# A change to a kernel

A Trainium2 kernel in Tile for eight cores. Each change is traced through the code before it is run; then its result is given, and at the end why.

## The inputs

From the reference program:

~~~python
D_MODEL = 1024
BATCH = 1
SEQ = 256
DEPTH = 1
HEAD_DIM = 64
FOX_HEADS = 6
DIL_CONFIGS = ((128, 1), (512, 4), (2048, 16))
DIL_HEADS_PER_GROUP = 2
DIL_GROUPS = len(DIL_CONFIGS)
DIL_HEADS = DIL_HEADS_PER_GROUP * DIL_GROUPS
MEM_HEADS = 4
MEM_LEN = 256
FOX_W = FOX_HEADS * HEAD_DIM
DIL_W = DIL_HEADS * HEAD_DIM
MEM_W = MEM_HEADS * HEAD_DIM
N_BRANCHES = 3
QBLK = 128
DBLK = 128
T5_BUCKETS = 32
T5_MAX_EXACT = T5_BUCKETS // 2
T5_MAX_DISTANCE = 2048
N_EXPERTS = 32
TOP_K = 4
D_FF_EXPERT = D_MODEL
SWIGLU_LIMIT = 7.0
SWIGLU_ALPHA = 1.702
EBLK = 128
LN_EPS = 1e-5
DEEPNORM_ALPHA = (2 * DEPTH) ** 0.25
DEEPNORM_BETA = (8 * DEPTH) ** -0.25
OFF_FOX_QKV = 0
OFF_FOX_F = OFF_FOX_QKV + 3 * FOX_W
OFF_DIL_QKV = OFF_FOX_F + FOX_HEADS
OFF_MEM_Q = OFF_DIL_QKV + 3 * DIL_W
OFF_GATES = OFF_MEM_Q + MEM_W
D_IN = OFF_GATES + N_BRANCHES * D_MODEL
kernel_name = 'hybrid_fox_dilated_mem_moe_block'
~~~

The reference program's inputs, by name, type and shape, before any split over the cores:

~~~text
x: bfloat16 [1, 256, 1024]
mem: bfloat16 [1, 256, 1024]
w_in: bfloat16 [1, 1024, 5638]
b_fgate: bfloat16 [1, 6]
t5_bias: bfloat16 [32, 6]
w_mem_kv: bfloat16 [1, 1024, 512]
w_br_fox: bfloat16 [1, 384, 1024]
w_br_dil: bfloat16 [1, 384, 1024]
w_br_mem: bfloat16 [1, 256, 1024]
w_out: bfloat16 [1, 1024, 1024]
ln1_g: bfloat16 [1, 1024]
ln1_b: bfloat16 [1, 1024]
w_router: bfloat16 [1, 1024, 32]
b_router: bfloat16 [1, 32]
w_exp_in: bfloat16 [1, 32, 1024, 2048]
b_exp_in: bfloat16 [1, 32, 2048]
w_exp_out: bfloat16 [1, 32, 1024, 1024]
b_exp_out: bfloat16 [1, 32, 1024]
ln2_g: bfloat16 [1, 1024]
ln2_b: bfloat16 [1, 1024]
~~~

## The kernel

This version passes the check below.

~~~python
import math
import numpy as np
import ml_dtypes
from concourse import bass, mybir
BF = mybir.dt.bfloat16
F32 = mybir.dt.float32
ALU = mybir.AluOpType
ACT = mybir.ActivationFunctionType
AX = mybir.AxisListType
GROUPS = [list(range(8))]
NEG = -1.0e30
ALPHA = 2.0 ** 0.25
C = 64
NOV = 192
TAIL = ((0, 512), (512, 256), (768, 256))
AXES = ("core_a", "core_b", "hbm")
def input_shard_spec():
    return {
        "w_br_fox": (None, None, AXES),
        "w_br_dil": (None, None, AXES),
        "w_br_mem": (None, None, AXES),
        "w_out": (None, AXES, None),
        "w_exp_in": (None, AXES, None, None),
        "b_exp_in": (None, AXES, None),
        "w_exp_out": (None, AXES, None, None),
        "b_exp_out": (None, AXES, None),
    }
def _bucket(dist):
    d = np.asarray(dist, dtype=np.int32)
    nf = np.maximum(d, 16).astype(np.float32)
    large = 16 + (np.log(nf / np.float32(16)) / np.float32(math.log(2048 / 16)) * np.float32(16)).astype(np.int32)
    large = np.minimum(large, 31)
    return np.where(d < 16, d, large)
def _bias_tables():
    t = np.zeros((8, 33, 512), np.float32)
    i = np.arange(512)
    d = 255 - i
    for c in range(8):
        if c < 3:
            ok = d >= 0
        elif c < 6:
            dil = (1, 4, 16)[c - 3]
            ok = (d >= 0) & (d % dil == 0) & (d // dil <= 128)
            b = _bucket(np.clip(d, 0, None))
            for k in range(512):
                if ok[k]:
                    t[c, b[k], k] = 1.0
        else:
            ok = np.ones(512, bool)
        t[c, 32] = np.where(ok, 0.0, NEG)
    return t.astype(ml_dtypes.bfloat16)
def _percore():
    f = np.zeros((8, 128, 4), np.float32)
    p = np.arange(128)
    for c in range(8):
        f[c, :, 0] = (p // 16 == c)
        f[c, :, 1] = -1.0 if c < 3 else 0.0
    return f.astype(np.float32)
def kernel(tc, ins, outs):
    nc = tc.nc
    ET = mybir.EngineType
    with tc.manual_schedule(engines={ET.SP, ET.PE}):
        _body(tc, ins, outs)
def _body(tc, ins, outs):
    nc = tc.nc
    ET = mybir.EngineType
    v, s, g, pe, sp = nc.vector, nc.scalar, nc.gpsimd, nc.tensor, nc.sync
    out = outs[0]
    x = ins["x"][0]
    mem = ins["mem"][0]
    w_in = ins["w_in"][0]
    w_mem = ins["w_mem_kv"][0]
    pc_d = nc.inline_tensor(_percore(), name="pc_tab")
    oht_d = nc.inline_tensor(_bias_tables(), name="oht_tab")
    per = tc.alloc_tile_pool(name="per", bufs=1)
    ex0 = tc.alloc_tile_pool(name="ex0", bufs=1)
    att = tc.alloc_tile_pool(name="att", bufs=1)
    psA = tc.alloc_tile_pool(name="psA", bufs=1, space=bass.MemoryType.PSUM)
    drm = tc.alloc_tile_pool(name="drm", bufs=1, space=bass.MemoryType.DRAM)
    def ps(shape, dt=F32, tag="b", bufs=None):
        return psA.tile(shape, dt, tag=tag, bufs={"b": 3, "c": 4, "w": 1}[tag], name=tag)
    big = []
    def bound(i, depth):
        if len(big) >= depth:
            tc.add_manual_dep(i.ins, big[-depth].ins.name,
                              mybir.DependencyInfo(mybir.DependencyClass.Sync, mybir.DependencyReason.DATA),
                              reason="bound the DMA backlog")
        big.append(i)
    def W(val, lo, hi):
        return nc.s_assert_within(val, lo, hi, skip_runtime_bounds_check_because="bounded by core index")
    x_sb = att.tile([128, 2, 1024], BF, name="x_sb")
    srct = att.tile([128, 2, 1024], BF, name="srct")
    xr = x.rearrange("(c p) d -> p c d", p=128)
    mr = mem.rearrange("(c p) d -> p c d", p=128)
    bound(sp.dma_start(out=x_sb[:], in_=xr), 5)
    ones = per.tile([128, 128], BF, name="ones")
    onesb = ones
    v.memset(ones[:], 1.0)
    idt = per.tile([128, 4, 128], BF, name="idt")
    ident, flip, ntri, ustr = (idt[:, i, :] for i in range(4))
    nones = att.tile([128, 128], BF, name="nones")
    v.memset(nones[:], -1.0)
    g.affine_select(ident, ones[:], pattern=[[-1, 128]], compare_op=ALU.is_equal, fill=0.0, base=0, channel_multiplier=1)
    g.affine_select(ntri, nones[:], pattern=[[1, 128]], compare_op=ALU.is_ge, fill=0.0, base=0, channel_multiplier=-1)
    g.affine_select(flip, ones[:], pattern=[[1, 128]], compare_op=ALU.is_equal, fill=0.0, base=-127, channel_multiplier=1)
    iot = per.tile([128, C], BF, name="iot")
    g.iota(iot[:], pattern=[[1, C]], base=1, channel_multiplier=0, allow_small_or_imprecise_dtypes=True)
    iota1 = iot[:]
    pid = sp.partition_id()
    is3 = (pid >= 3)
    is6 = (pid >= 6)
    oht = att.tile([33, 512], BF, name="oht")
    tab = att.tile([33, 2], BF, name="tab")
    pc = att.tile([128, 4], F32, name="pc")
    wf = att.tile([128, 8, 2], BF, name="wf")
    bfg = att.tile([1, 2], BF, name="bfg")
    wq = att.tile([128, 8, 128], BF, name="wq")
    wk = att.tile([128, 8, 128], BF, name="wk")
    wv = att.tile([128, 8, 128], BF, name="wv")
    wg = att.tile([128, 8, 3, 128], BF, name="wg")
    wbr = att.tile([128, 8, 128], BF, name="wbr")
    wo = att.tile([128, 1024], BF, name="wo")
    B = att.tile([128, 2, 384], BF, name="B")
    vec = att.tile([2, 512], BF, name="vec")
    vd = drm.tile([2, 512], BF, name="vd")
    vdap = vd[:]
    br = per.tile([128, 32], BF, name="br")
    b1 = per.tile([128, 2048], BF, name="b1")
    b2 = per.tile([128, 1024], BF, name="b2")
    v.memset(tab[:], 1.0)
    v.memset(oht[:], 0.0)
    v.memset(wf[:], 0.0)
    g.memset(B[:], 0.0)
    g.memset(srct[:], 0.0)
    v.memset(br[:], 0.0)
    v.memset(b1[:], 0.0)
    v.memset(b2[:], 0.0)
    ldum = per.tile([128, 1], F32, name="ldum")
    v.memset(ldum[:], 1.0)
    s.activation(ldum[:], ldum[:], ACT.Softplus)
    qoff = W(sp.snap(pid * 128 + is3 * (1158 - 384) + is6 * (2310 - 1158 - 384)), 0, 2438)
    koff = W(sp.snap(qoff * (1 - is6)), 0, 1414)
    moff = W(sp.snap((pid - 6) * is6 * 128), 0, 128)
    lt6 = sp.snap(1 - is6)
    ge6 = sp.snap(is6 * 1)
    toff = W(sp.snap((pid - 3) * 2 * is3 * (1 - is6)), 0, 4)
    foff = W(sp.snap(1152 + pid * 2 * (1 - is3)), 1152, 1156)
    boff = W(sp.snap(pid * 2 * (1 - is3)), 0, 4)
    def kp(ap):
        return ap.rearrange("(k p) n -> p k n", p=128)
    def after(i, j):
        tc.add_manual_dep(i.ins, j.ins.name, mybir.DependencyInfo(mybir.DependencyClass.Sync, mybir.DependencyReason.DATA),
                          reason="waits for the load of the other branch")
    def on6(dst, sr):
        return sp.dma_start(out=dst, in_=sr, cond=(ge6 != 0))
    def on0(dst, sr, a_):
        b_ = sp.dma_start(out=dst, in_=sr, cond=(lt6 != 0))
        tc.declare_no_dep(b_.ins, a_.ins, reason="one of the two runs")
        bound(b_, 4)
    sp.dma_start(out=tab[0:32, :], in_=ins["t5_bias"][:, bass.ds(toff, 2)])
    sp.dma_start(out=oht[:], in_=oht_d[bass.ds(pid, 1), :, :].rearrange("o p n -> (o p) n"), cond=(lt6 != 0))
    bound(sp.dma_start(out=wq[:], in_=kp(w_in[:, bass.ds(qoff, 128)])), 4)
    sp.dma_start(out=wf[:], in_=kp(w_in[:, bass.ds(foff, 2)]), cond=(lt6 != 0))
    wka = on6(wk[:], kp(w_mem[:, bass.ds(moff, 128)]))
    sp.dma_start(out=bfg[:], in_=ins["b_fgate"][:, bass.ds(boff, 2)])
    on0(wk[:], kp(w_in[:, bass.ds(koff + 384, 128)]), wka)
    sp.dma_start(out=srct[:], in_=mr, cond=(ge6 != 0))
    wva = on6(wv[:], kp(w_mem[:, bass.ds(moff + 256, 128)]))
    sp.dma_start(out=pc[:], in_=pc_d[bass.ds(pid, 1), :, :].rearrange("o p n -> (o p) n"))
    on0(wv[:], kp(w_in[:, bass.ds(koff + 768, 128)]), wva)
    XS = att.tile([128, 2, 8, 256], BF, name="XS")
    xT = XS[:, 0]
    selp = pe.snap(pe.partition_id() >= 6)
    selp = W(selp, 0, 1)
    sTk = [XS[:, bass.ds(selp, 1), k, :].rearrange("p o n -> p (o n)") for k in range(8)]
    def transp(dst, sr):
        for q in range(2):
            p_ = ps([128, 4, 256], BF)
            for kk in range(4):
                for ch in range(2):
                    pe.transpose(p_[:, kk, ch * 128:(ch + 1) * 128], sr[:, ch, (q * 4 + kk) * 128:(q * 4 + kk + 1) * 128], ident)
            if q == 0:
                v.tensor_copy(dst[:, q * 4:q * 4 + 4, :], p_[:])
            else:
                s.copy(dst[:, q * 4:q * 4 + 4, :], p_[:])
    G4T = per.tile([128, 256], BF, name="G4T")
    v.memset(G4T[:], 0.0)
    def warm(n):
        pw = ps([128, 512], tag="w")
        for _ in range(n):
            pe.matmul(pw[:], lhsT=ident, rhs=idt[:].rearrange("p a b -> p (a b)"), start=True, stop=True)
    pt = ps([2, 512], tag="c")
    pe.matmul(pt[:], lhsT=tab[:], rhs=oht[:], start=True, stop=True)
    v.tensor_copy(vec[:], pt[:])
    transp(XS[:, 0], x_sb)
    for b in range(3):
        if b == 0:
            sp.dma_start(out=vd[:], in_=vec[:])
        if b == 2:
            sp.dma_start(out=B[:], in_=bass.AP(vdap.tensor, vdap.offset, [[1, 128], [512, 2], [1, 384]]), cond=(lt6 != 0))
        bound(sp.dma_start(out=wg[:, :, b, :], in_=kp(w_in[:, bass.ds(pid * 128 + 2566 + b * 1024, 128)])), 4)
    for nm_, h0, nh in (("w_br_fox", 0, 3), ("w_br_dil", 3, 3), ("w_br_mem", 6, 2)):
        bound(sp.dma_start(out=wbr[:, h0:h0 + nh, :], in_=ins[nm_][0].rearrange("(h p) n -> p h n", p=128)), 5)
    bound(sp.dma_start(out=wo[:], in_=ins["w_out"][0]), 5)
    lnq = per.tile([4, 4, 256], BF, name="lnq")
    for i, nm_ in enumerate(("ln1_g", "ln1_b", "ln2_g", "ln2_b")):
        g.dma_start(out=lnq[:, i, :], in_=ins[nm_][0].rearrange("(q f) -> q f", q=4))
    wr = per.tile([128, 4, 64], BF, name="wr")
    g.dma_start(out=wr[:], in_=ins["w_router"][0].rearrange("(q p j) n -> p q (j n)", q=4, j=2))
    g.dma_start(out=br[0:1, :], in_=ins["b_router"][:, :])
    g.dma_start(out=b1[0:4, :], in_=ins["b_exp_in"][0])
    g.dma_start(out=b2[0:4, :], in_=ins["b_exp_out"][0])
    w1v = ins["w_exp_in"][0]
    w2v = ins["w_exp_out"][0]
    def load_expert(pool, e):
        w1 = pool.tile([128, 8, 2048], BF, name=f"w1_{e}", tag=f"w1_{e % 3}")
        w2 = pool.tile([128, 8, 1024], BF, name=f"w2_{e}", tag=f"w2_{e % 3}")
        kk = 4 if e == 3 else 2
        dep = 3 if e == 3 else 4
        for nn in (0, 2, 1, 3):
            for k0 in range(0, 8, kk):
                bound(sp.dma_start(out=w1[:, k0:k0 + kk, nn * 512:(nn + 1) * 512],
                                   in_=kp(w1v[e, k0 * 128:(k0 + kk) * 128, nn * 512:(nn + 1) * 512])), dep + 1 if nn == 0 and e in (0, 3) else dep)
        for c0, cw in (TAIL if e == 3 else ((0, 512), (512, 512))):
            kk = 4 if e == 3 else 2
            for k0 in range(0, 8, kk):
                bound(sp.dma_start(out=w2[:, k0:k0 + kk, c0:c0 + cw],
                                   in_=kp(w2v[e, k0 * 128:(k0 + kk) * 128, c0:c0 + cw])), 5 if e == 3 else dep)
        return w1, w2
    Wt = {}
    Wt[0] = load_expert(ex0, 0)
    Wt[1] = load_expert(ex0, 1)
    LG = att.tile([128, 8, 8], F32, name="LG")
    OTA = att.tile([128, 8, 256], BF, name="OTA")
    YR = per.tile([128, 2, 1024], BF, name="YR")
    H = per.tile([128, 2, 1024], BF, name="H")
    GA = per.tile([128, 2, 64], BF, name="GA")
    cctx = tc.collective(replica_groups=GROUPS, shared_outs=[LG[:], OTA[:], YR[:], H[:], GA[:]], sems=12)
    cc = cctx.__enter__()
    S = cc.sems
    def send(i, dst, srct_, **kw):
        return cc.remote_dma_broadcast_einops(dst, srct_, remote_sem=S[i], **kw)
    def xchg(i, dst, srct_, **kw):
        inc = send(i, dst, srct_, **kw)
        cc.wait_inc(S[i], inc, acquire=[dst])
    def hilo(name, p_, scale):
        hi = att.tile([128, 256], BF, name=name + "h")
        lo = att.tile([128, 256], BF, name=name + "l")
        v.tensor_scalar(hi[:], p_[:], scale, None, op0=ALU.mult)
        v.scalar_tensor_tensor(lo[:], in0=p_[:], scalar=scale, in1=hi[:], op0=ALU.mult, op1=ALU.subtract)
        return hi, lo
    p_ = ps([128, 256])
    for k in range(8):
        pe.matmul(p_[:], lhsT=wq[:, k, :], rhs=xT[:, k, :], start=k == 0, stop=k == 7)
    qh, ql = hilo("q", p_, 0.125)
    pf = ps([128, 2, 2])
    for ch in range(2):
        for k in range(8):
            pe.matmul(pf[:, ch, :], lhsT=xT[:, k, ch * 128:(ch + 1) * 128], rhs=wf[:, k, :], start=k == 0, stop=False)
        pe.matmul(pf[:, ch, :], lhsT=ones[0:1, :], rhs=bfg[:], start=False, stop=True)
    transp(XS[:, 1], srct)
    selz = per.tile([128, 240], BF, name="selz")
    selc = att.tile([128, 240], BF, name="selc")
    L32 = per.tile([128, 128], F32, name="L32")
    cls = att.tile([128, 32], F32, name="cls")
    qsel = att.tile([4, 128], BF, name="qsel")
    fa = att.tile([128, 4], F32, name="fa")
    s.activation(fa[:], pf[:].rearrange("p a b -> p (a b)"), ACT.Softplus, scale=-1.0)
    lf = att.tile([128, 4], F32, name="lf")
    v.tensor_scalar(lf[:], fa[:], pc[:, 1:2], None, op0=ALU.mult)
    lfs = att.tile([128, 2, 4], BF, name="lfs")
    lfb = att.tile([128, 8, 128], BF, name="lfb")
    v.tensor_copy(lfs[:, 0, :], lf[:])
    s.copy(lfb[:, 0:4], lfs[:, 0, :].unsqueeze(2).to_broadcast([128, 4, 128]))
    v.tensor_sub(lfs[:, 1, :], lf[:], lfs[:, 0, :])
    v.tensor_copy(lfb[:, 4:8], lfs[:, 1, :].unsqueeze(2).to_broadcast([128, 4, 128]))
    psc = [ps([128, 256], tag="c") for _ in range(4)]
    pk = ps([128, 256])
    for k in range(8):
        mm_ = pe.matmul(pk[:], lhsT=wk[:, k, :], rhs=sTk[k], start=k == 0, stop=k == 7)
        if k == 0:
            after(mm_, wka)
    kh_, kl = hilo("k", pk, 1.0)
    for i in range(2):
        for h in range(2):
            l0, l1 = lfb[:, i * 4 + h, :], lfb[:, i * 4 + 2 + h, :]
            for hf in range(2):
                p_ = psc[h * 2 + hf]
                pe.matmul(p_[:, 0:128], lhsT=l0, rhs=ntri, start=i == 0, stop=False, skip_group_check=True)
                pe.matmul(p_[:, 128:256], lhsT=l0, rhs=nones[:], start=False, stop=False, skip_group_check=True)
                pe.matmul(p_[:, 128:256], lhsT=l1, rhs=ntri, start=False, stop=False, skip_group_check=True)
    st = att.tile([128, 8], F32, name="st")
    stv = st[:].rearrange("p (i two) -> p i two", two=2)
    P32 = att.tile([128, 4, 256], F32, name="P32")
    for h in range(2):
        for hf in range(2):
            pe.matmul(psc[h * 2 + hf][:], lhsT=flip, rhs=B[:, h, 128 - 128 * hf:384 - 128 * hf], start=False, stop=False, skip_group_check=True)
    for hf in range(2):
        qs = slice(hf * 128, (hf + 1) * 128)
        for j, (qq, kk) in enumerate(((ql, kh_), (qh, kl), (qh, kh_))):
            for h in range(2):
                hs = slice(h * 64, (h + 1) * 64)
                pe.matmul(psc[h * 2 + hf][:], lhsT=qq[hs, qs], rhs=kk[hs, :], start=False, stop=j == 2, skip_group_check=True)
    pv = ps([128, 2, 128])
    for ch in range(2):
        for k in range(8):
            mm_ = pe.matmul(pv[:, ch, :], lhsT=sTk[k][:, ch * 128:(ch + 1) * 128], rhs=wv[:, k, :], start=k == 0, stop=k == 7)
            if ch == 0 and k == 0:
                after(mm_, wva)
    vv = att.tile([128, 2, 128], BF, name="vv")
    for i in (0, 2, 1, 3):
        v.reduce_max(stv[:, i, 0:1], psc[i][:], axis=AX.X, negate=True)
        s.activation(P32[:, i, :], psc[i][:], ACT.Exp, bias=stv[:, i, 0:1], accum_out=stv[:, i, 1:2])
    inc0 = send(0, LG[:], st[:], repeat="R p f -> S p R f")
    v.tensor_copy(vv[:], pv[:])
    rden = att.tile([128, 4], F32, name="rden")
    v.reciprocal(rden[:], stv[:, :, 1])
    Pb = att.tile([128, 4, 256], BF, name="Pb")
    for i in range(4):
        if i % 2 == 0:
            v.tensor_scalar(Pb[:, i, :], P32[:, i, :], rden[:, i:i + 1], None, op0=ALU.mult)
        else:
            s.mul(Pb[:, i, :], P32[:, i, :], rden[:, i:i + 1])
    PT = att.tile([128, 2, 2, 256], BF, name="PT")
    oT = att.tile([128, 256], BF, name="oT")
    po = ps([128, 256])
    for h in range(2):
        p_ = ps([128, 2, 256], BF)
        for kc in range(2):
            for hf in range(2):
                pe.transpose(p_[:, kc, hf * 128:(hf + 1) * 128], Pb[:, h * 2 + hf, kc * 128:(kc + 1) * 128], ident)
        if h == 0:
            v.tensor_copy(PT[:, h], p_[:])
        else:
            s.copy(PT[:, h], p_[:])
    for h in range(2):
        for kc in range(2):
            pe.matmul(po[h * 64:(h + 1) * 64, :], lhsT=vv[:, kc, h * 64:(h + 1) * 64], rhs=PT[:, h, kc, :], start=kc == 0, stop=kc == 1)
    v.tensor_copy(oT[:], po[:])
    inc1 = send(1, OTA[:], oT[:], repeat="R p f -> S p R f")
    cc.wait_inc(S[0], inc0, acquire=[LG[:]])
    cc.wait_inc(S[1], inc1, acquire=[OTA[:]])
    LGv = LG[:].rearrange("p r (i two) -> p r i two", two=2)
    M = att.tile([128, 4], F32, name="M")
    v.tensor_tensor(M[:], in0=LGv[:, 3, :, 0], in1=LGv[:, 4, :, 0], op=ALU.min)
    v.tensor_tensor(M[:], in0=M[:], in1=LGv[:, 5, :, 0], op=ALU.min)
    dd = att.tile([128, 3, 4], F32, name="dd")
    v.tensor_sub(dd[:], M[:].unsqueeze(1).to_broadcast([128, 3, 4]), LGv[:, 3:6, :, 0])
    s.activation(dd[:], dd[:], ACT.Exp)
    v.tensor_mul(dd[:], dd[:], LGv[:, 3:6, :, 1])
    v.tensor_add(M[:], dd[:, 0, :], dd[:, 1, :])
    v.tensor_add(M[:], M[:], dd[:, 2, :])
    v.reciprocal(M[:], M[:])
    v.tensor_mul(dd[:], dd[:], M[:].unsqueeze(1).to_broadcast([128, 3, 4]))
    wb = att.tile([128, 3, 2, 2, 64], BF, name="wb")
    ddv = dd[:].rearrange("p g (h c) -> p g c h", h=2)
    for hf in range(2):
        v.tensor_copy(wb[:, :, hf], ddv[:, :, hf, :].unsqueeze(3).to_broadcast([128, 3, 2, 64]))
    gt = att.tile([128, 3, 256], F32, name="gt")
    for b in range(3):
        p_ = ps([128, 256])
        for k in range(8):
            pe.matmul(p_[:], lhsT=wg[:, k, b, :], rhs=xT[:, k, :], start=k == 0, stop=k == 7)
        s.activation(gt[:, b, :], p_[:], ACT.Tanh, scale=0.5)
    WB = [ps([128, 2, 256], tag="c") for _ in range(2)]
    for gi in range(3):
        for hf in range(2):
            pe.matmul(WB[gi // 2][:, gi % 2, hf * 128:(hf + 1) * 128], lhsT=wb[:, gi, hf].rearrange("p h f -> p (h f)"), rhs=ident,
                      start=True, stop=True)
    OTs = att.tile([128, 3, 256], BF, name="OTs")
    for gi in range(3):
        v.tensor_tensor(OTs[:, gi, :], in0=OTA[:, 3 + gi, :], in1=WB[gi // 2][:, gi % 2, :], op=ALU.mult)
    tb = att.tile([128, 3, 256], F32, name="tb")
    for b, (r0, r1) in ((0, (0, 3)), (2, (6, 8)), (1, (3, 6))):
        p_ = ps([128, 256])
        for r_ in range(r0, r1):
            pe.matmul(p_[:], lhsT=wbr[:, r_, :], rhs=OTs[:, r_ - 3, :] if b == 1 else OTA[:, r_, :], start=r_ == r0, stop=r_ == r1 - 1)
        v.scalar_tensor_tensor(tb[:, b, :], in0=gt[:, b, :], scalar=1.0, in1=p_[:], op0=ALU.add, op1=ALU.mult)
    mg = att.tile([128, 256], BF, name="mg")
    v.tensor_add(tb[:, 0, :], tb[:, 0, :], tb[:, 2, :])
    v.tensor_add(mg[:], tb[:, 0, :], tb[:, 1, :])
    yp = att.tile([128, 2, 1024], BF, name="yp", tag="P32")
    for ch in range(2):
        for n in range(2):
            p_ = ps([128, 512])
            pe.matmul(p_[:], lhsT=mg[:, ch * 128:(ch + 1) * 128], rhs=wo[:, n * 512:(n + 1) * 512], start=True, stop=True)
            if n == 0:
                v.tensor_scalar(yp[:, ch, n * 512:(n + 1) * 512], p_[:], 0.5 / ALPHA, None, op0=ALU.mult)
            else:
                s.mul(yp[:, ch, n * 512:(n + 1) * 512], p_[:], 0.5 / ALPHA)
    xchg(2, YR[:], yp[:], rearrange="R (S t) c f -> S (R t) c f", sizes={"t": 16})
    v.scalar_tensor_tensor(ustr, in0=ntri, scalar=-1.0, in1=ident, op0=ALU.mult, op1=ALU.subtract)
    v.memset(selz[:], 0.0)
    v.reduce_sum(cls[:, 0:16], ident.rearrange("p (b t) -> p t b", b=8), axis=AX.X)
    v.tensor_copy(selz[:, 112:128], cls[:, 0:16])
    v.tensor_scalar(selc[:], selz[:], pc[:, 0:1], None, op0=ALU.mult)
    v.reduce_sum(cls[:].rearrange("p (a t) -> p a t", a=2), ident.rearrange("p (a b t) -> p a t b", a=2, b=4), axis=AX.X)
    v.tensor_scalar(L32[:].rearrange("p (a b t) -> p a b t", a=2, b=4),
                    cls[:].rearrange("p (a t) -> p a t", a=2).unsqueeze(2).to_broadcast([128, 2, 4, 16]), 1.0 / 1024.0, None, op0=ALU.mult)
    v.tensor_copy(qsel[:].rearrange("p (a b t) -> p a b t", a=2, b=4),
                  ident[0:4, 0:4].unsqueeze(1).unsqueeze(3).to_broadcast([4, 2, 4, 16]))
    lnp = per.tile([128, 4, 256], BF, name="lnp")
    for i in range(2):
        p_ = ps([128, 2, 256])
        pe.matmul(p_[:], lhsT=qsel[:], rhs=lnq[:, i * 2:i * 2 + 2, :], start=True, stop=True)
        s.copy(lnp[:, i * 2:i * 2 + 2, :], p_[:])
    pr1 = [ps([128, 128], tag="c") for _ in range(2)]
    for j in range(8):
        for z in range(2):
            pe.matmul(pr1[z][:], lhsT=selc[:, 112 - 16 * j:240 - 16 * j], rhs=x_sb[:, j // 4, (j % 4) * 256 + z * 128:(j % 4) * 256 + z * 128 + 128],
                      start=j == 0, stop=False, skip_group_check=True)
    mhalf = per.tile([128, 1], F32, name="mhalf")
    v.memset(mhalf[:], -0.5)
    epsr = per.tile([128, 2], F32, name="epsr")
    v.memset(epsr[:], 0.0)
    v.memset(epsr[:, 1:2], 256.0 * 1e-5 / (ALPHA * ALPHA))
    def ln_stats_start():
        p_ = ps([128, 2], tag="c")
        pe.matmul(p_[:], lhsT=L32[:], rhs=epsr[:], start=True, stop=False, skip_group_check=True)
        return p_
    def layer_norm(i, pr, pst, outt):
        st2 = per.tile([128, 2, 2], F32, name="st2", tag="st2", bufs=2)
        sq = per.tile([128, 2, 128], F32, name="sq", tag="sq")
        mvs = per.tile([128, 2], F32, name="mvs", tag="mvs", bufs=2)
        hpre = per.tile([128, 256], F32, name="hpre", tag="hpre")
        for z in range(2):
            s.activation(sq[:, z], pr[z][:], ACT.Square, accum_out=st2[:, z, 1:2])
            v.reduce_sum(st2[:, 1 - z, 0:1], pr[1 - z][:], axis=AX.X)
        for z in range(2):
            pe.matmul(pst[:], lhsT=L32[:], rhs=st2[:, z], start=False, stop=z == 1, skip_group_check=True)
        mean = per.tile([128, 2], F32, name="mean", tag="mean", bufs=2)
        v.tensor_copy(mean[:], pst[:])
        v.scalar_tensor_tensor(mvs[:, 0:1], in0=mean[:, 0:1], scalar=mean[:, 0:1], in1=mean[:, 1:2], op0=ALU.mult, op1=ALU.subtract, reverse1=True)
        g.tensor_tensor(mvs[:, 1:2], in0=mvs[:, 0:1], in1=mhalf[:], op=ALU.pow)
        for z in range(2):
            zz = slice(z * 128, (z + 1) * 128)
            v.scalar_tensor_tensor(hpre[:, zz], in0=pr[z][:], scalar=mean[:, 0:1], in1=lnp[:, 2 * i, zz], op0=ALU.subtract, op1=ALU.mult)
        v.scalar_tensor_tensor(outt, in0=hpre[:], scalar=mvs[:, 1:2], in1=lnp[:, 2 * i + 1, :], op0=ALU.mult, op1=ALU.add)
        return hpre, mvs[:, 1:2]
    pst1 = ln_stats_start()
    warm(5)
    for j in range(8):
        for z in range(2):
            pe.matmul(pr1[z][:], lhsT=selz[:, 112 - 16 * j:240 - 16 * j], rhs=YR[:, j // 4, (j % 4) * 256 + z * 128:(j % 4) * 256 + z * 128 + 128],
                      start=False, stop=j == 7, skip_group_check=True)
    hp = per.tile([128, 256], BF, name="hp")
    hlo = per.tile([128, 256], BF, name="hlo")
    h32 = per.tile([128, 256], F32, name="h32")
    hpre, rstd = layer_norm(0, pr1, pst1, hp[:])
    inc = 0
    for c in range(2):
        inc += send(3, H[:, c, :], hp[c * 64:(c + 1) * 64, :], repeat="R (q t) f -> S (R t) (q f)", sizes={"t": 16})
    v.scalar_tensor_tensor(h32[:], in0=hpre[:], scalar=rstd, in1=lnp[:, 1, :], op0=ALU.mult, op1=ALU.add)
    v.tensor_sub(hlo[:], h32[:], hp[:])
    pT = [ps([128, 2, 128], BF) for _ in range(2)]
    for i, hh in enumerate((hp, hlo)):
        for j in range(2):
            pe.transpose(pT[i][:, j, :], hh[:, j::2], ident)
    hT = per.tile([128, 4, 128], BF, name="hT")
    for i in range(2):
        for j in range(2):
            o_ = hT[:, i * 2 + j, :].rearrange("p (q c t) -> p q c t", c=2, q=4)
            i_ = pT[i][:, j, :].rearrange("p (c q t) -> p q c t", c=2, q=4)
            if i == 0:
                v.tensor_copy(o_, i_)
            else:
                s.copy(o_, i_)
    pl = ps([32, 32])
    pe.matmul(pl[:], lhsT=ones[:, 0:32], rhs=br[:], start=True, stop=False)
    for i in range(2):
        for k in range(8):
            pe.matmul(pl[:], lhsT=hT[:, i * 2 + k % 2, (k // 2) * 32:(k // 2) * 32 + 32], rhs=wr[:, k // 2, (k % 2) * 32:(k % 2) * 32 + 32], start=False, stop=i == 1 and k == 7)
    m8 = per.tile([32, 8], F32, name="m8")
    v.max(m8[:], pl[:])
    nm1 = per.tile([32, 1], F32, name="nm1")
    v.tensor_scalar(nm1[:], m8[:, 0:1], -1.0, None, op0=ALU.mult)
    ee = per.tile([32, 32], F32, name="ee")
    s.activation(ee[:], pl[:], ACT.Exp, bias=nm1[:])
    sm = per.tile([32, 1], F32, name="sm")
    v.scalar_tensor_tensor(ee[:], in0=pl[:], scalar=m8[:, 3:4], in1=ee[:], op0=ALU.is_ge, op1=ALU.mult, accum_out=sm[:])
    v.reciprocal(sm[:], sm[:])
    gx = per.tile([32, 64], BF, name="gx")
    v.tensor_scalar(gx[:, 0:32], ee[:], sm[:], None, op0=ALU.mult)
    v.scalar_tensor_tensor(gx[:, 32:64], in0=ee[:], scalar=sm[:], in1=gx[:, 0:32], op0=ALU.mult, op1=ALU.subtract)
    cc.wait_inc(S[3], inc, acquire=[H[:]])
    xchg(4, GA[:], gx[:], repeat="R (c t) f -> S (R t) c f", sizes={"c": 2})
    att.release()
    ex2 = tc.alloc_tile_pool(name="ex2", bufs=1, reuse_waits="tile")
    mo = tc.alloc_tile_pool(name="mo", bufs=1, reuse_waits="tile")
    Wt[2] = load_expert(ex2, 2)
    pid_v = v.partition_id()
    G4 = mo.tile([128, 2, 4], F32, name="G4")
    v.tensor_tensor(G4[:], in0=GA[:, :, bass.ds(pid_v * 4, 4)], in1=GA[:, :, bass.ds(pid_v * 4 + 32, 4)], op=ALU.add)
    mk = mo.tile([128, 2, 4], BF, name="mk")
    v.tensor_scalar(mk[:], G4[:], 0.0, None, op0=ALU.is_gt)
    warm(9)
    pp = ps([128, 2, 4])
    pe.matmul(pp[:, 0, :], lhsT=ustr, rhs=mk[:, 0, :], start=True, stop=True)
    pe.matmul(pp[:, 1, :], lhsT=onesb[:], rhs=mk[:, 0, :], start=True, stop=False)
    pe.matmul(pp[:, 1, :], lhsT=ustr, rhs=mk[:, 1, :], start=False, stop=True)
    pcn = ps([128, 4])
    for ch in range(2):
        pe.matmul(pcn[:], lhsT=onesb[:], rhs=mk[:, ch, :], start=ch == 0, stop=ch == 1)
    pm = mo.tile([128, 2, 4], F32, name="pm")
    v.scalar_tensor_tensor(pm[:], in0=pp[:], scalar=1.0, in1=mk[:], op0=ALU.add, op1=ALU.mult)
    D = mo.tile([128, 2, 4, C], BF, name="D")
    GD = mo.tile([128, 2, 4, 2, C], BF, name="GD")
    for e0, ne in ((0, 1), (1, 3)):
        for ch in range(2):
            v.tensor_tensor(D[:, ch, e0:e0 + ne], in0=iota1.unsqueeze(1).to_broadcast([128, ne, C]),
                            in1=pm[:, ch, e0:e0 + ne].unsqueeze(2).to_broadcast([128, ne, C]), op=ALU.is_equal)
    mx = mo.tile([128, 1], F32, name="mx")
    mxi = mo.tile([128, 1], mybir.dt.int32, name="mxi")
    v.reduce_max(mx[:], pcn[:], axis=AX.X)
    v.tensor_copy(mxi[:], mx[:])
    xg = mo.tile([128, 4, 8, C], BF, name="xg")
    for ch in range(2):
        for dup in range(2):
            g.tensor_tensor(GD[:, ch, :, dup, :], in0=D[:, ch], in1=G4[:, ch, :].unsqueeze(2).to_broadcast([128, 4, C]), op=ALU.mult)
    g4b = mo.tile([128, 2, 4], BF, name="g4b")
    v.tensor_copy(g4b[:], G4[:])
    actb = mo.tile([128, 4, 8, C], BF, name="actb")
    Y = mo.tile([128, 4, 1024], BF, name="Y")
    GT = mo.tile([128, 4, 256], BF, name="GT")
    acc = [[None, None], [None, None]]
    yp2 = mo.tile([128, 2, 1024], BF, name="yp2")
    def combine(n, e):
        for ch in range(2):
            pe.matmul(acc[n][ch][:], lhsT=GT[:, e, ch * 128:(ch + 1) * 128], rhs=Y[:, e, n * 512:(n + 1) * 512],
                      start=False, stop=False, skip_group_check=True)
    def gather(e):
        for kq in range(2):
            p_ = ps([128, 4, C])
            for k4 in range(4):
                k = kq * 4 + k4
                for ch in range(2):
                    pe.matmul(p_[:, k4, :], lhsT=H[:, ch, k * 128:(k + 1) * 128], rhs=D[:, ch, e, :], start=ch == 0, stop=ch == 1)
            if kq == 0:
                v.tensor_copy(xg[:, e, 0:4, :], p_[:])
            else:
                s.copy(xg[:, e, 4:8, :], p_[:])
    def overflow():
        W1 = ex2.tile([128, 8, 2048], BF, name="w1_o", tag="w1_2")
        W2 = ex2.tile([128, 8, 1024], BF, name="w2_o", tag="w2_2")
        scr = ex0.tile([128, 8, 2048], BF, name="scr", tag="w1_1")
        flat = scr[:].rearrange("p k n -> p (k n)")
        pos = [0]
        def carve(n, dt=BF):
            w = n * (2 if dt == F32 else 1)
            ap = flat[:, pos[0]:pos[0] + w]
            pos[0] += w
            return ap.bitcast(F32) if dt == F32 else ap
        xo = carve(8 * NOV).rearrange("p (k n) -> p k n", k=8)
        ao = carve(8 * NOV).rearrange("p (k n) -> p k n", k=8)
        Do = carve(2 * NOV).rearrange("p (k n) -> p k n", k=2)
        Go = carve(2 * NOV).rearrange("p (k n) -> p k n", k=2)
        Yo = carve(2048).rearrange("p (k n) -> p k n", k=2)
        GTo = carve(512).rearrange("p (k n) -> p k n", k=2)
        pj = carve(8, F32).rearrange("p (c e) -> p c e", c=2)
        gg, ll, th = carve(NOV, F32), carve(NOV, F32), carve(NOV, F32)
        for e in range(4):
            for k0 in range(0, 8, 2):
                g.dma_start(out=W1[:, k0:k0 + 2, :], in_=kp(w1v[e, k0 * 128:(k0 + 2) * 128, :]))
            for k0 in range(0, 8, 4):
                g.dma_start(out=W2[:, k0:k0 + 4, :], in_=kp(w2v[e, k0 * 128:(k0 + 4) * 128, :]))
            for j in range(NOV // C):
                v.tensor_scalar(pj, pm[:], -float(C * (j + 1)), None, op0=ALU.add)
                for ch in range(2):
                    v.tensor_tensor(Do[:, ch, j * C:(j + 1) * C], in0=iota1, in1=pj[:, ch, e:e + 1].to_broadcast([128, C]), op=ALU.is_equal)
            for ch in range(2):
                v.tensor_tensor(Go[:, ch, :], in0=Do[:, ch, :], in1=G4[:, ch, e:e + 1].to_broadcast([128, NOV]), op=ALU.mult)
            for k in range(8):
                p_ = ps([128, NOV])
                for ch in range(2):
                    pe.matmul(p_[:], lhsT=H[:, ch, k * 128:(k + 1) * 128], rhs=Do[:, ch, :], start=ch == 0, stop=ch == 1)
                v.tensor_copy(xo[:, k, :], p_[:])
            for mc, mw in ((0, 128), (1, NOV - 128)):
                p_ = ps([128, 256], BF)
                for ch in range(2):
                    pe.transpose(p_[0:mw, ch * 128:(ch + 1) * 128], Go[:, ch, mc * 128:mc * 128 + mw], ident)
                v.tensor_copy(GTo[0:mw, mc, :], p_[0:mw, :])
            for m in range(8):
                pgl = [ps([128, NOV]) for _ in range(2)]
                for dst, mm in ((pgl[0], m), (pgl[1], m + 8)):
                    pe.matmul(dst[:], lhsT=b1[:, mm * 128:(mm + 1) * 128], rhs=ident[:, e:e + 1].to_broadcast([128, NOV]), start=True, stop=False)
                    for k in range(8):
                        pe.matmul(dst[:], lhsT=W1[:, k, mm * 128:(mm + 1) * 128], rhs=xo[:, k, :], start=False, stop=k == 7)
                v.tensor_scalar(gg, pgl[0][:], 7.0, 0.5, op0=ALU.min, op1=ALU.mult)
                s.activation(th, gg, ACT.Tanh, scale=1.702)
                v.tensor_scalar(ll, pgl[1][:], 7.0, -7.0, op0=ALU.min, op1=ALU.max)
                v.scalar_tensor_tensor(th, in0=th, scalar=1.0, in1=gg, op0=ALU.add, op1=ALU.mult)
                v.scalar_tensor_tensor(ao[:, m, :], in0=ll, scalar=1.0, in1=th, op0=ALU.add, op1=ALU.mult)
            for mc, mw in ((0, 128), (1, NOV - 128)):
                for n in range(2):
                    py = ps([128, 512])
                    for k in range(8):
                        pe.matmul(py[0:mw, :], lhsT=ao[:, k, mc * 128:mc * 128 + mw], rhs=W2[:, k, n * 512:(n + 1) * 512], start=k == 0, stop=k == 7)
                    v.tensor_copy(Yo[0:mw, mc, n * 512:(n + 1) * 512], py[0:mw, :])
                    for ch in range(2):
                        pe.matmul(acc[n][ch][:], lhsT=GTo[0:mw, mc, ch * 128:(ch + 1) * 128], rhs=Yo[0:mw, mc, n * 512:(n + 1) * 512],
                                  start=False, stop=False, skip_group_check=True)
    def mm1(e, half):
        w1 = Wt[e][0]
        pg = ps([128, 4, C])
        pl_ = ps([128, 4, C])
        for dst, m0 in ((pg, half * 4), (pl_, half * 4 + 8)):
            for mi in range(4):
                mm = m0 + mi
                pe.matmul(dst[:, mi, :], lhsT=b1[:, mm * 128:(mm + 1) * 128], rhs=ident[:, e:e + 1].to_broadcast([128, C]),
                          start=mi == 0, stop=False, skip_group_check=True)
            for kh in range(0, 8, 4):
                for mi in range(4):
                    mm = m0 + mi
                    for k in range(kh, kh + 4):
                        pe.matmul(dst[:, mi, :], lhsT=w1[:, k, mm * 128:(mm + 1) * 128], rhs=xg[:, e, k, :],
                                  start=False, stop=k == 7, skip_group_check=True)
        if e == 3:
            warm(3)
        gg = mo.tile([128, 4 * C], F32, name="gg", tag="gg", bufs=2)
        ll = mo.tile([128, 4 * C], F32, name="ll", tag="ll", bufs=2)
        th = mo.tile([128, 4 * C], F32, name="th", tag="th", bufs=2)
        v.tensor_scalar(gg[:], pg[:].rearrange("p a c -> p (a c)"), 7.0, 0.5, op0=ALU.min, op1=ALU.mult)
        s.activation(th[:], gg[:], ACT.Tanh, scale=1.702)
        v.tensor_scalar(ll[:], pl_[:].rearrange("p a c -> p (a c)"), 7.0, -7.0, op0=ALU.min, op1=ALU.max)
        v.scalar_tensor_tensor(th[:], in0=th[:], scalar=1.0, in1=gg[:], op0=ALU.add, op1=ALU.mult)
        v.scalar_tensor_tensor(actb[:, e, half * 4:half * 4 + 4, :].rearrange("p a c -> p (a c)"), in0=ll[:], scalar=1.0, in1=th[:],
                               op0=ALU.add, op1=ALU.mult)
    def mm2(e):
        w2 = Wt[e][1]
        for n in range(2):
            py = ps([128, 512], tag="w" if n == 0 else "b")
            for k in range(8):
                p0 = (k % 2) * C
                pe.matmul(py[p0:p0 + C, :], lhsT=actb[:, e, k, :], rhs=w2[:, k, n * 512:(n + 1) * 512], start=k < 2, stop=k >= 6,
                          skip_group_check=True)
            if n == 0:
                v.tensor_copy(Y[:, e, n * 512:(n + 1) * 512], py[:])
            else:
                s.copy(Y[:, e, n * 512:(n + 1) * 512], py[:])
    def tail_mm2(ti):
        e, w2 = 3, Wt[3][1]
        c0, cw = TAIL[ti]
        hw = cw // 2
        pys = [ps([128, hw], tag="b" if ti == 1 else "w")[:], ps([128, hw])[:]]
        for k in range(8):
            p0 = (k % 2) * C
            for z in range(2):
                cz = c0 + z * hw
                pe.matmul(pys[z][p0:p0 + C, :], lhsT=actb[:, e, k, :], rhs=w2[:, k, cz:cz + hw],
                          start=k < 2, stop=k >= 6, skip_group_check=True)
        v.tensor_copy(Y[:, e, c0:c0 + hw], pys[0])
        s.copy(Y[:, e, c0 + hw:c0 + cw], pys[1])
    def tail_send(ti):
        e = 3
        c0, cw = TAIL[ti]
        n, o0 = c0 // 512, c0 % 512
        for ch in range(2):
            pe.matmul(acc[n][ch][:, o0:o0 + cw], lhsT=GT[:, e, ch * 128:(ch + 1) * 128], rhs=Y[:, e, c0:c0 + cw],
                      start=False, stop=c0 + cw == (n + 1) * 512, skip_group_check=True)
        v.tensor_scalar(yp2[:, 0, c0:c0 + cw], acc[n][0][:, o0:o0 + cw], 1.0 / ALPHA, None, op0=ALU.mult)
        s.mul(yp2[:, 1, c0:c0 + cw], acc[n][1][:, o0:o0 + cw], 1.0 / ALPHA)
        xchg(5 + ti, YR[:, :, c0:c0 + cw], yp2[:, :, c0:c0 + cw],
             rearrange="R (S t) c f -> S (R t) c f", sizes={"t": 16})
    gather(0)
    mm1(0, 0)
    mm1(0, 1)
    p_ = ps([128, 4, 256], BF)
    for e_ in range(4):
        for ch in range(2):
            pe.transpose(p_[:, e_, ch * 128:(ch + 1) * 128], GD[:, ch, e_].rearrange("p d c -> p (d c)"), ident)
    v.tensor_copy(GT[:, 0:2], p_[:, 0:2])
    s.copy(GT[:, 2:4], p_[:, 2:4])
    p_ = ps([4, 256], BF)
    for ch in range(2):
        pe.transpose(p_[:, ch * 128:(ch + 1) * 128], g4b[:, ch, :], ident)
    v.tensor_copy(G4T[0:4, :], p_[:])
    gather(1)
    for n in range(2):
        for ch in range(2):
            acc[n][ch] = ps([128, 512], tag="c")
            pe.matmul(acc[n][ch][:], lhsT=G4T[:, ch * 128:(ch + 1) * 128], rhs=b2[:, n * 512:(n + 1) * 512],
                      start=True, stop=False, skip_group_check=True)
    for e in (1, 2):
        mm1(e, 0)
        mm2(e - 1)
        mm1(e, 1)
        if e == 2:
            tc.mark_branch_hint_location("ovf", "LikelyTaken", [ET.PE])
        gather(e + 1)
        for n in range(2):
            combine(n, e - 1)
    mm2(2)
    for n in range(2):
        combine(n, 2)
    Wt[3] = load_expert(ex0, 3)
    most = nc.values_load(mxi[0:1, 0:1], engines=[ET.PE, ET.DVE, ET.Activation, ET.Pool], min_val=0, max_val=256,
                          skip_runtime_bounds_check_because="a count of 256 tokens")
    with tc.If(most > C, preferred_fallthrough_block=True, label="ovf"):
        overflow()
    for half in range(2):
        mm1(3, half)
    tail_mm2(0)
    tail_mm2(1)
    tail_send(0)
    tail_mm2(2)
    tail_send(1)
    tail_send(2)
    pr2 = [ps([128, 128]) for _ in range(2)]
    for i, hh in enumerate((hp, hlo)):
        for z in range(2):
            pe.matmul(pr2[z][:], lhsT=ident, rhs=hh[:, z * 128:(z + 1) * 128], start=i == 0, stop=False, skip_group_check=True)
    order = sorted(range(8), key=lambda j: (j % 4, j // 4))
    for i, j in enumerate(order):
        if j == 3:
            warm(3)
        for z in range(2):
            pe.matmul(pr2[z][:], lhsT=selz[:, 112 - 16 * j:240 - 16 * j], rhs=YR[:, j // 4, (j % 4) * 256 + z * 128:(j % 4) * 256 + z * 128 + 128],
                      start=False, stop=i == 7, skip_group_check=True)
    pst2 = ln_stats_start()
    fo = mo.tile([128, 256], BF, name="fo")
    layer_norm(1, pr2, pst2, fo[:])
    incs = []
    for z in range(4):
        c, u = z // 2, z % 2
        incs.append(send(8 + z, H[:, c, u * 512:(u + 1) * 512], fo[c * 64 + u * 32:c * 64 + u * 32 + 32, :],
                         repeat="R (q t) f -> S (R t) (q f)", sizes={"t": 16}))
    for z in range(4):
        c, u = z // 2, z % 2
        cc.wait_inc(S[8 + z], incs[z], acquire=[H[:, c, u * 512:(u + 1) * 512]])
    cctx.__exit__(None, None, None)
    for z in range(4):
        c, u = z // 2, z % 2
        sp.dma_start(out=out[0, c * 128:(c + 1) * 128, u * 512:(u + 1) * 512], in_=H[:, c, u * 512:(u + 1) * 512])
    mo.release()
    ex2.release()
    drm.release()
    psA.release()
    ex0.release()
    per.release()
~~~

## The check

Each version is built for the chip and then run in the instruction-level simulator with its race detector on. The run must end, and the outputs must be finite and agree with the reference within bounds. A version can fail by a data race, a semaphore race, a deadlock, NaN or inf, wrong values, a read of memory that it has not written, or a refusal by the build. The simulator fills memory that was never written with NaN and refuses most reads of bytes that still belong to an earlier tile. Tile gives a tile its slot at its first write; tiles of one tag take their slots in the order in which the code first writes them, while other ready work may be reordered; a deadlock over slots is found when the kernel is built. The race detector takes semaphore waits and drains, with what follows from them, as order. Queue order serves between TensorE's matmuls and transposes, except in the row-tile case below; on another engine it does not order a compute instruction's write after an earlier compute instruction's read, whatever the distance. It also counts as data races, when nothing orders them, two engines on one PSUM bank and 32-partition quadrant, reads included; two matmuls from different row tiles of one tiling mode into one bank and quadrant; and two Pool instructions in which different Q7 cores both read or both write the same 16 partitions, the cores being counted from each operand's start partition. A wait on an engine's compute instruction covers its earlier compute instructions. Most reads of SBUF or PSUM bytes last written under another tensor's name are refused, padding included.

## Change 1, to the kernel above

~~~diff
--- before.py
+++ after.py
@@ -135,6 +135,10 @@
     v.memset(br[:], 0.0)
     v.memset(b1[:], 0.0)
     v.memset(b2[:], 0.0)
+    pid_s = s.partition_id()
+    toff = W(s.snap((pid_s - 3) * 2 * (pid_s >= 3) * (1 - (pid_s >= 6))), 0, 4)
+    s.dma_start(out=tab[0:32, :], in_=ins["t5_bias"][:, bass.ds(toff, 2)])
+    s.dma_start(out=oht[:], in_=oht_d[bass.ds(pid_s, 1), :, :].rearrange("o p n -> (o p) n"))
     ldum = per.tile([128, 1], F32, name="ldum")
     v.memset(ldum[:], 1.0)
     s.activation(ldum[:], ldum[:], ACT.Softplus)
@@ -143,7 +147,6 @@
     moff = W(sp.snap((pid - 6) * is6 * 128), 0, 128)
     lt6 = sp.snap(1 - is6)
     ge6 = sp.snap(is6 * 1)
-    toff = W(sp.snap((pid - 3) * 2 * is3 * (1 - is6)), 0, 4)
     foff = W(sp.snap(1152 + pid * 2 * (1 - is3)), 1152, 1156)
     boff = W(sp.snap(pid * 2 * (1 - is3)), 0, 4)
     def kp(ap):
@@ -157,8 +160,6 @@
         b_ = sp.dma_start(out=dst, in_=sr, cond=(lt6 != 0))
         tc.declare_no_dep(b_.ins, a_.ins, reason="one of the two runs")
         bound(b_, 4)
-    sp.dma_start(out=tab[0:32, :], in_=ins["t5_bias"][:, bass.ds(toff, 2)])
-    sp.dma_start(out=oht[:], in_=oht_d[bass.ds(pid, 1), :, :].rearrange("o p n -> (o p) n"), cond=(lt6 != 0))
     bound(sp.dma_start(out=wq[:], in_=kp(w_in[:, bass.ds(qoff, 128)])), 4)
     sp.dma_start(out=wf[:], in_=kp(w_in[:, bass.ds(foff, 2)]), cond=(lt6 != 0))
     wka = on6(wk[:], kp(w_mem[:, bass.ds(moff, 128)]))
@@ -235,7 +236,7 @@
     YR = per.tile([128, 2, 1024], BF, name="YR")
     H = per.tile([128, 2, 1024], BF, name="H")
     GA = per.tile([128, 2, 64], BF, name="GA")
-    cctx = tc.collective(replica_groups=GROUPS, shared_outs=[LG[:], OTA[:], YR[:], H[:], GA[:]], sems=12)
+    cctx = tc.collective(replica_groups=GROUPS, shared_outs=[LG[:], OTA[:], YR[:], H[:], GA[:]], sems=13)
     cc = cctx.__enter__()
     S = cc.sems
     def send(i, dst, srct_, **kw):
@@ -307,6 +308,7 @@
             mm_ = pe.matmul(pv[:, ch, :], lhsT=sTk[k][:, ch * 128:(ch + 1) * 128], rhs=wv[:, k, :], start=k == 0, stop=k == 7)
             if ch == 0 and k == 0:
                 after(mm_, wva)
+    warm(3)
     vv = att.tile([128, 2, 128], BF, name="vv")
     for i in (0, 2, 1, 3):
         v.reduce_max(stv[:, i, 0:1], psc[i][:], axis=AX.X, negate=True)
@@ -346,7 +348,7 @@
     v.tensor_tensor(M[:], in0=M[:], in1=LGv[:, 5, :, 0], op=ALU.min)
     dd = att.tile([128, 3, 4], F32, name="dd")
     v.tensor_sub(dd[:], M[:].unsqueeze(1).to_broadcast([128, 3, 4]), LGv[:, 3:6, :, 0])
-    s.activation(dd[:], dd[:], ACT.Exp)
+    dexp = s.activation(dd[:], dd[:], ACT.Exp)
     v.tensor_mul(dd[:], dd[:], LGv[:, 3:6, :, 1])
     v.tensor_add(M[:], dd[:, 0, :], dd[:, 1, :])
     v.tensor_add(M[:], M[:], dd[:, 2, :])
@@ -361,15 +363,19 @@
         p_ = ps([128, 256])
         for k in range(8):
             pe.matmul(p_[:], lhsT=wg[:, k, b, :], rhs=xT[:, k, :], start=k == 0, stop=k == 7)
-        s.activation(gt[:, b, :], p_[:], ACT.Tanh, scale=0.5)
+        ga_ = s.activation(gt[:, b, :], p_[:], ACT.Tanh, scale=0.5)
+        if b >= 1:
+            after(ga_, dexp)
     WB = [ps([128, 2, 256], tag="c") for _ in range(2)]
     for gi in range(3):
         for hf in range(2):
             pe.matmul(WB[gi // 2][:, gi % 2, hf * 128:(hf + 1) * 128], lhsT=wb[:, gi, hf].rearrange("p h f -> p (h f)"), rhs=ident,
                       start=True, stop=True)
+    WS = att.tile([128, 3, 256], BF, name="WS")
+    s.copy(WS[:, 0:2], WB[0][:])
+    s.copy(WS[:, 2], WB[1][:, 0])
     OTs = att.tile([128, 3, 256], BF, name="OTs")
-    for gi in range(3):
-        v.tensor_tensor(OTs[:, gi, :], in0=OTA[:, 3 + gi, :], in1=WB[gi // 2][:, gi % 2, :], op=ALU.mult)
+    v.tensor_tensor(OTs[:], in0=OTA[:, 3:6, :], in1=WS[:], op=ALU.mult)
     tb = att.tile([128, 3, 256], F32, name="tb")
     for b, (r0, r1) in ((0, (0, 3)), (2, (6, 8)), (1, (3, 6))):
         p_ = ps([128, 256])
@@ -380,15 +386,17 @@
     v.tensor_add(tb[:, 0, :], tb[:, 0, :], tb[:, 2, :])
     v.tensor_add(mg[:], tb[:, 0, :], tb[:, 1, :])
     yp = att.tile([128, 2, 1024], BF, name="yp", tag="P32")
-    for ch in range(2):
-        for n in range(2):
+    warm(3)
+    for n in range(2):
+        for ch in range(2):
             p_ = ps([128, 512])
             pe.matmul(p_[:], lhsT=mg[:, ch * 128:(ch + 1) * 128], rhs=wo[:, n * 512:(n + 1) * 512], start=True, stop=True)
-            if n == 0:
+            if ch == 0:
                 v.tensor_scalar(yp[:, ch, n * 512:(n + 1) * 512], p_[:], 0.5 / ALPHA, None, op0=ALU.mult)
             else:
                 s.mul(yp[:, ch, n * 512:(n + 1) * 512], p_[:], 0.5 / ALPHA)
-    xchg(2, YR[:], yp[:], rearrange="R (S t) c f -> S (R t) c f", sizes={"t": 16})
+        xchg((2, 12)[n], YR[:, :, n * 512:(n + 1) * 512], yp[:, :, n * 512:(n + 1) * 512],
+             rearrange="R (S t) c f -> S (R t) c f", sizes={"t": 16})
     v.scalar_tensor_tensor(ustr, in0=ntri, scalar=-1.0, in1=ident, op0=ALU.mult, op1=ALU.subtract)
     v.memset(selz[:], 0.0)
     v.reduce_sum(cls[:, 0:16], ident.rearrange("p (b t) -> p t b", b=8), axis=AX.X)
@@ -439,10 +447,10 @@
         return hpre, mvs[:, 1:2]
     pst1 = ln_stats_start()
     warm(5)
-    for j in range(8):
+    for j in sorted(range(8), key=lambda j: (j % 4, j // 4)):
         for z in range(2):
             pe.matmul(pr1[z][:], lhsT=selz[:, 112 - 16 * j:240 - 16 * j], rhs=YR[:, j // 4, (j % 4) * 256 + z * 128:(j % 4) * 256 + z * 128 + 128],
-                      start=False, stop=j == 7, skip_group_check=True)
+                      start=False, stop=False, skip_group_check=True)
     hp = per.tile([128, 256], BF, name="hp")
     hlo = per.tile([128, 256], BF, name="hlo")
     h32 = per.tile([128, 256], F32, name="h32")
@@ -452,6 +460,7 @@
         inc += send(3, H[:, c, :], hp[c * 64:(c + 1) * 64, :], repeat="R (q t) f -> S (R t) (q f)", sizes={"t": 16})
     v.scalar_tensor_tensor(h32[:], in0=hpre[:], scalar=rstd, in1=lnp[:, 1, :], op0=ALU.mult, op1=ALU.add)
     v.tensor_sub(hlo[:], h32[:], hp[:])
+    warm(4)
     pT = [ps([128, 2, 128], BF) for _ in range(2)]
     for i, hh in enumerate((hp, hlo)):
         for j in range(2):
@@ -493,7 +502,7 @@
     v.tensor_tensor(G4[:], in0=GA[:, :, bass.ds(pid_v * 4, 4)], in1=GA[:, :, bass.ds(pid_v * 4 + 32, 4)], op=ALU.add)
     mk = mo.tile([128, 2, 4], BF, name="mk")
     v.tensor_scalar(mk[:], G4[:], 0.0, None, op0=ALU.is_gt)
-    warm(9)
+    warm(14)
     pp = ps([128, 2, 4])
     pe.matmul(pp[:, 0, :], lhsT=ustr, rhs=mk[:, 0, :], start=True, stop=True)
     pe.matmul(pp[:, 1, :], lhsT=onesb[:], rhs=mk[:, 0, :], start=True, stop=False)
@@ -637,17 +646,23 @@
                 v.tensor_copy(Y[:, e, n * 512:(n + 1) * 512], py[:])
             else:
                 s.copy(Y[:, e, n * 512:(n + 1) * 512], py[:])
-    def tail_mm2(ti):
+    pyt = {}
+    yps = []
+    def tail_mm2(ti, k0=0, k1=8):
         e, w2 = 3, Wt[3][1]
         c0, cw = TAIL[ti]
         hw = cw // 2
-        pys = [ps([128, hw], tag="b" if ti == 1 else "w")[:], ps([128, hw])[:]]
-        for k in range(8):
+        if k0 == 0:
+            pyt[ti] = [ps([128, hw], tag="b" if ti == 1 else "w")[:], ps([128, hw])[:]]
+        pys = pyt[ti]
+        for k in range(k0, k1):
             p0 = (k % 2) * C
             for z in range(2):
                 cz = c0 + z * hw
                 pe.matmul(pys[z][p0:p0 + C, :], lhsT=actb[:, e, k, :], rhs=w2[:, k, cz:cz + hw],
                           start=k < 2, stop=k >= 6, skip_group_check=True)
+        if k1 < 8:
+            return
         v.tensor_copy(Y[:, e, c0:c0 + hw], pys[0])
         s.copy(Y[:, e, c0 + hw:c0 + cw], pys[1])
     def tail_send(ti):
@@ -655,10 +670,12 @@
         c0, cw = TAIL[ti]
         n, o0 = c0 // 512, c0 % 512
         for ch in range(2):
-            pe.matmul(acc[n][ch][:, o0:o0 + cw], lhsT=GT[:, e, ch * 128:(ch + 1) * 128], rhs=Y[:, e, c0:c0 + cw],
+            m_ = pe.matmul(acc[n][ch][:, o0:o0 + cw], lhsT=GT[:, e, ch * 128:(ch + 1) * 128], rhs=Y[:, e, c0:c0 + cw],
                       start=False, stop=c0 + cw == (n + 1) * 512, skip_group_check=True)
-        v.tensor_scalar(yp2[:, 0, c0:c0 + cw], acc[n][0][:, o0:o0 + cw], 1.0 / ALPHA, None, op0=ALU.mult)
-        s.mul(yp2[:, 1, c0:c0 + cw], acc[n][1][:, o0:o0 + cw], 1.0 / ALPHA)
+            if ti == 2:
+                tc.declare_no_dep(m_.ins, yps[-2 + ch].ins, reason="other columns of the bank")
+        yps.append(v.tensor_scalar(yp2[:, 0, c0:c0 + cw], acc[n][0][:, o0:o0 + cw], 1.0 / ALPHA, None, op0=ALU.mult))
+        yps.append(s.mul(yp2[:, 1, c0:c0 + cw], acc[n][1][:, o0:o0 + cw], 1.0 / ALPHA))
         xchg(5 + ti, YR[:, :, c0:c0 + cw], yp2[:, :, c0:c0 + cw],
              rearrange="R (S t) c f -> S (R t) c f", sizes={"t": 16})
     gather(0)
@@ -702,8 +719,9 @@
     tail_mm2(0)
     tail_mm2(1)
     tail_send(0)
-    tail_mm2(2)
+    tail_mm2(2, 0, 4)
     tail_send(1)
+    tail_mm2(2, 4, 8)
     tail_send(2)
     pr2 = [ps([128, 128]) for _ in range(2)]
     for i, hh in enumerate((hp, hlo)):
@@ -730,7 +748,7 @@
     cctx.__exit__(None, None, None)
     for z in range(4):
         c, u = z // 2, z % 2
-        sp.dma_start(out=out[0, c * 128:(c + 1) * 128, u * 512:(u + 1) * 512], in_=H[:, c, u * 512:(u + 1) * 512])
+        (sp, s)[u].dma_start(out=out[0, c * 128:(c + 1) * 128, u * 512:(u + 1) * 512], in_=H[:, c, u * 512:(u + 1) * 512])
     mo.release()
     ex2.release()
     drm.release()
~~~

### Trace

1. Hunks in order.
- Loads of `tab` and `oht` move from SP to the ACT queue, with `pid_s`, a new `toff`, and no `cond` on `oht`.
- `sems=13` replaces 12.
- `warm(3)` is added after the `pv` matmuls: tag "w", operands `ident` and `idt`.
- `dexp` names the Exp; the gate Tanh for b=1,2 gets `after(ga_, dexp)`.
- `WS` [128,3,256] BF is new, filled by two ACT copies from `WB`; a single multiply makes `OTs`.
- `warm(3)` is added before the `yp` loop, the loop order is swapped, and the exchange is split over S[2] and S[12].
- `pr1` matmuls are reordered with `stop=False`.
- `warm(4)` is added before `pT`, and `warm(9)` becomes `warm(14)`.
- `tail_mm2` takes a k range; `tail_send` drops a dependency for ti=2; `tail_mm2(2)` is split around `tail_send(1)`.
- Half of the output stores go to ACT.

2. Table loads. `toff` is `(pid_s - 3) * 2 * (pid_s >= 3) * (1 - (pid_s >= 6))`: core 0 gives 0, core 4 gives 2, core 5 gives 4, core 7 gives 0, all within 0..4. Could the unconditional `oht` load hurt cores 6 and 7? Their tables have zeros in rows 0..31, and `np.where(ok, 0.0, NEG)` with `ok` all ones puts zeros in row 32. Those are the bytes the memset already left. The memsets of `tab` and `oht` stand before the new loads, so Tile sees the write order. The DMA is plain, with no cast, and issues from ACT, which the Trainium skill's DMA page allows for HWDGE. Closed.

3. Semaphore count. Used indices are 0, 1, 2, 3, 4, 5..7 from `5 + ti`, 8..11 from `8 + z`, and 12 from `(2, 12)[n]`. That is 13 distinct names, each used for one stream, matching `sems=13`.

4. First new `warm(3)`. The body is `pe.matmul(pw[:], lhsT=ident, rhs=idt[:].rearrange("p a b -> p (a b)"), ...)`. The moving operand is the whole tile: 4 × 128 = 512 columns. Who has written those columns at this place?
- `idt[:, 0, :]` is `ident`, by `g.affine_select(ident, ...)`.
- `idt[:, 1, :]` is `flip`, by affine_select.
- `idt[:, 2, :]` is `ntri`, by affine_select.
- `idt[:, 3, :]` is `ustr`. Its only writer is `v.scalar_tensor_tensor(ustr, in0=ntri, scalar=-1.0, in1=ident, ...)`, which stands after the `yp` exchange.

In the kernel before the change, the first call is `warm(5)` after `ln_stats_start()`, which follows that writer. The new call follows the `pv` matmuls, far ahead of it.

5. Can scheduling put the `ustr` write first? PE is under `manual_schedule`, so the warm matmuls keep their written place. The DVE write of `ustr` comes later in the code and overlaps bytes that the warm matmuls read, so Tile tracks a write-after-read and holds the write behind them. On every schedule, columns 384..511 of the moving operand are unwritten. No memset covers `idt`; only `ones`, `nones` and other tiles get one. `idt` lies in pool `per`, allocated first with `bufs=1`, so no earlier tile left data there. This is a read of never-written memory, on all eight cores and in all three trips of the call.

6. Does the result matter? Columns 384..511 of `pw` would hold NaN. `pw` is never read, and later "w" tiles begin with `start=True` matmuls over the columns they use. The NaN would therefore not reach an output; the fault is the read itself. The second `warm(3)`, before the `yp` loop, also precedes the `ustr` write and repeats the read. `warm(4)` and `warm(14)` follow the write and are clean in this respect.

7. Gate order. `dexp` is before the Tanh calls in the code, and its inputs are `dd`, then `M` and `LGv`, from the exchange on S[0]. Nothing feeding it needs a Tanh result, so the new edges add no cycle.

8. `WS`. `WB[0][:]` is [128,2,256] into `WS[:, 0:2]`; `WB[1][:, 0]` is [128,256] into `WS[:, 2]`. The half `WB[1][:, 1]` was never written and is not read. `wb` is BF and passes through an identity, so BF storage loses nothing. ACT may read PSUM, and the multiply has both inputs in SBUF at partition 0. The growth is 1536 bytes.

9. Split `yp` exchange. For n=0 both `ch` halves of columns 0..511 are written before the send, by DVE and ACT. The order of `pr1` becomes 0,4,1,5,2,6,3,7; j=0,4,1,5 read columns below 512 and the rest read above, each covered by its `acquire`. Losing the stop flag changes nothing here: on hardware, the Trainium skill's PSUM page says, `last_mm` has no observable effect, and the `pr1` matmuls carry `skip_group_check=True`. The `tail_send(1)` matmuls also end without a stop before their evacuation.

10. Dropped dependency at ti=2. `yps` then holds v0, s0, v1, s1, so `yps[-2 + ch]` is v1 for ch=0 and s1 for ch=1, the readers of `acc[1][ch]`. Could PE write that bank during the read? The matmul reads all of `Y[:, e, 768:1024]`, so it waits for both `v.tensor_copy` and `s.copy` of `tail_mm2(2)`. Those depend on k=4..7, issued on PE after the matmuls feeding v1 and s1, so v1 and s1 become ready earlier and stand earlier in the code. A wait on the copies then covers them. DVE and ACT are not under the manual schedule, so this rests on that readiness order.

11. Split `tail_mm2(2)`. At k=0..3 it takes "w", freed by the DVE copy of `tail_mm2(0)`, and "b", whose slot three back is the `tail_mm2(0)` tile freed by ACT. Neither needs `tail_send(1)`. No slot cycle appears.

12. Weighing. The certain fault, and the earliest met, is the read of `idt[:, 3, :]` by the first new `warm(3)`. The dropped dependency is only a remote possibility and comes much later. The forecast is a failure on the read of unwritten memory; a report as NaN in the matmul result is the nearest alternative, since the fill is NaN.

Verdict before the run: it reads memory that it has not written, or goes out of bounds (chance of passing: 4 in 100).

### Result

The version read memory that it had not written, or went out of bounds.

~~~text
concourse.bass_interp.WorkerFailure: Worker process crashed during simulation: 1 (exit code 1), 2 (exit code 1), 3 (exit code 1), 4 (exit code 1), 5 (exit code 1), 6 (exit code 1), 7 (exit code 1), 8 (exit code 1)
Worker 1 raised RuntimeError: Attempt to read data for sbuf tensor idt_115 (id: 9) accessed memory that's partially uninitialized
(The other workers' errors are in this exception's `raised`, and on stderr.)
~~~

## Trying a fix

Steps 4 and 5 of the trace found this fault: tensor `idt_115` is `idt`, and its partly uninitialized bytes are `idt[:, 3, :]`, read by both early `warm(3)` calls. A repair must write `ustr` before either call; its inputs `ntri` and `ident` allow that directly behind the `affine_select` lines.

~~~diff
--- before.py
+++ after.py
@@ -104,4 +104,5 @@
     g.affine_select(ntri, nones[:], pattern=[[1, 128]], compare_op=ALU.is_ge, fill=0.0, base=0, channel_multiplier=-1)
     g.affine_select(flip, ones[:], pattern=[[1, 128]], compare_op=ALU.is_equal, fill=0.0, base=-127, channel_multiplier=1)
+    v.scalar_tensor_tensor(ustr, in0=ntri, scalar=-1.0, in1=ident, op0=ALU.mult, op1=ALU.subtract)
     iot = per.tile([128, C], BF, name="iot")
     g.iota(iot[:], pattern=[[1, C]], base=1, channel_multiplier=0, allow_small_or_imprecise_dtypes=True)
@@ -398,5 +399,4 @@
         xchg((2, 12)[n], YR[:, :, n * 512:(n + 1) * 512], yp[:, :, n * 512:(n + 1) * 512],
              rearrange="R (S t) c f -> S (R t) c f", sizes={"t": 16})
-    v.scalar_tensor_tensor(ustr, in0=ntri, scalar=-1.0, in1=ident, op0=ALU.mult, op1=ALU.subtract)
     v.memset(selz[:], 0.0)
     v.reduce_sum(cls[:, 0:16], ident.rearrange("p (b t) -> p t b", b=8), axis=AX.X)
~~~

With `ustr` written at the start, all 512 moving columns of every `warm` call hold data, and Tile orders the matmuls behind that write. Values, tile sizes and slot counts stay the same. The crash may have hidden a later fault: the dependency dropped at `ti == 2` rests on `yps` of the second send standing ahead of the last `Y` copies on DVE and ACT. That order is likely, so a pass is expected. Chance of passing: 86 in 100.

The patched version passed the check.

The run confirms that the early write of `ustr` removes the refused read, and that nothing it hid fails the check; the patched version was not run on a chip. The patch cures the fault and gives up no part of the change. The early DVE write now waits for `ntri` and `ident` from Pool. The try's "must write `ustr` before either call" is too strong: a memset of `idt[:, 3, :]` ahead of both calls would also fill those bytes.

## Why change 1 failed

The check's text lists a read of memory that the version has not written as a way to fail, and for the operands of a plain matmul that holds whether or not the result is used. Before the change only the order of the code protected these lines: the first `warm` stood behind the writer of `ustr`.

On a chip (not run) the matmul would multiply stale bytes into `pw`, which nothing reads. Later "w" tiles start with `start=True`, which the PSUM page says overwrites, so only the checker objects.

The trace in hindsight. Steps 4 and 5 decided it, and they hold: of 512 columns read, 384 were written. All eight workers crashed, as step 5 expected.

Recounted and right: 13 semaphores, `toff` of 0, 2, 4 and 0, 1536 bytes for `WS`, the `pr1` order, and the slots in step 11.

Step 10 rests partly on readiness order among DVE and ACT, as it admits. The patched version keeps that `declare_no_dep`, and the check accepted it in that run; this settles nothing about a chip. The same pass clears the ACT table loads, the split exchange and the split tail for the check.

To carry over. When a warm-up or filler matmul is added earlier in a kernel, check that every slice of its whole-tile operand has been written by that point, even if its result is never used.
